# A change to a kernel

A Trainium2 kernel in raw Bass. Each change is traced through the code before it is run; then its result is given, and at the end why.

## The inputs

From the reference program:

~~~python
D_MODEL = 1024
BATCH = 1
SEQ = 256
DEPTH = 1
HEAD_DIM = 64
SB_HEADS = (D_MODEL // 2) // HEAD_DIM
DIFF_HEADS = (D_MODEL // 2) // (2 * HEAD_DIM)
SB_WIDTH = SB_HEADS * HEAD_DIM
DIFF_WIDTH = DIFF_HEADS * 2 * HEAD_DIM
MIX_WIDTH = SB_WIDTH + DIFF_WIDTH
IN_WIDTH = 3 * MIX_WIDTH
D_FF = -(-8 * D_MODEL // (3 * 256)) * 256
Q_BLOCK = 128
ROPE_THETA = 10000.0
NORM_EPS = 1e-6
SUBLN_EPS = 1e-5
DEPTH_2 = 2
N_Q_HEADS = 8
N_KV_HEADS = 2
Q_PER_KV = N_Q_HEADS // N_KV_HEADS
WINDOW = 128
ATTN_BLOCK = 128
ATTN_Q_WIDTH = N_Q_HEADS * HEAD_DIM
ATTN_KV_WIDTH = N_KV_HEADS * HEAD_DIM
N_RET_HEADS = 8
RET_KEY_DIM = 32
RET_VAL_DIM = 64
RET_CHUNK = 128
RET_QK_WIDTH = N_RET_HEADS * RET_KEY_DIM
RET_V_WIDTH = N_RET_HEADS * RET_VAL_DIM
D_FF_DENSE = 2816
N_EXPERTS = 8
TOP_K = 2
D_FF_EXPERT = 1408
N_DENSE_LAYERS = (DEPTH_2 + 1) // 2
N_MOE_LAYERS = DEPTH_2 // 2
IN_WIDTH_2 = sum(IN_SIZES)
DEEPNORM_ALPHA = (2 * DEPTH_2) ** 0.25
DEEPNORM_BETA = (8 * DEPTH_2) ** -0.25
def setup_inputs(seed=0):
    out = dict(first_inputs(seed))
    for name, value in second_inputs(seed + 1).items():
        if name != "x":
            out[name + "_2"] = value
    return out
def setup_inputs(seed=0):
    import zlib
    import numpy as np
    out = dict(_drawn_inputs(seed))
    spreads = {}
    factors = {'diff_q_norm_g': 4.317,
     'diff_k_norm_g': 5.42,
     'lambda_q1': 55.884,
     'lambda_k2': 2.822,
     'diff_subln_g': 4.792,
     'ffn_norm_g': 4.291,
     'ln_emb_g_2': 2.692,
     'ln_emb_b_2': 2.697,
     'b_gate_2': 52.355,
     'sink_logits_2': 61.75,
     'decay_fwd_2': 21.896,
     'decay_bwd_2': 22.016,
     'w_o_attn_2': 2.729,
     'router_b_2': 52.558}
    for name, (base, spread) in spreads.items():
        noise = np.random.default_rng([zlib.crc32(name.encode()), seed]).standard_normal(out[name].shape)
        drawn = base * np.exp(spread * noise) if base else spread * noise
        out[name] = jnp.asarray(drawn.astype(out[name].dtype))
    for name, factor in factors.items():
        out[name] = (out[name] * factor).astype(out[name].dtype)
    return out
~~~

## The kernel

This version passes the check below. Parts that the changes do not touch are left out, as marked.

~~~python
import math
from contextlib import ExitStack
import numpy as np
import concourse.bass as bass
from concourse import mybir
F32 = mybir.dt.float32
F32R = mybir.dt.float32r
U32 = mybir.dt.uint32
ALU = mybir.AluOpType
ACT = mybir.ActivationFunctionType
AX = mybir.AxisListType
P = 128
T = 256
TT = T // P
D = 1024
KT = D // P
F_DENSE = 2816
F_EXPERT = 1408
EXPERTS = 8
# ... lines 20 to 22 left out
FT_DENSE = F_DENSE // P
FT_EXPERT = F_EXPERT // P
RING = 3
UNIT = 2048
# ... lines 27 to 30 left out
ALPHA = 4 ** 0.25
# ... lines 32 to 34 left out
U_MIX = [U_FFN1 + 33, U_FFN1 + 33 + 27 + 33]
# ... lines 36 to 39 left out
EXPERT_UNITS = [(kind, c, half) for c in range(3) for kind in "GU" for half in range(2)] + \
    [("D", c, part) for part in range(3) for c in range(2)]
PER_EXPERT = len(EXPERT_UNITS)
RAW_MOE = 2 * RING
W_MOE = RING + 1
FT = F_EXPERT // P
def unit_width(m):
    kind, c, part = EXPERT_UNITS[m % PER_EXPERT]
# ... lines 48 to 57 left out
ORDER1 = [("unit", 0), ("unit", 1), ("sb_z", 0), ("unit", 2), ("unit", 3), ("unit", 4), ("sb_cum", 0),
          ("unit", 5), ("unit", 6), ("sb_pv", 0), ("sb_z", 1), ("unit", 7), ("unit", 8),
          ("sb_cum", 1), ("rot", 0), ("unit", 9), ("sb_pv", 1), ("rot", 1), ("unit", 10), ("unit", 11), ("d_t", 0), ("d_s", 0),
# ... lines 61 to 69 stand in the diff
          ("unit", 17), ("ret_norm", 0), ("ret_s", 6), ("ret_pv", 5), ("ret_s", 7), ("unit", 18), ("ret_pv", 6),
# ... lines 71 to 76 stand in the diff
    c = np.arange(P, dtype=np.float32)[None, :]
# ... lines 78 to 103 left out
def two_blocks(nc, A, const_dram, out):
    with ExitStack() as ctx:
# ... lines 106 to 110 left out
        w_hi = sb("w_hi", [P, RING, UNIT], F32R)
        w_lo = sb("w_lo", [P, RING, UNIT], F32R)
        xt_hi = sb("xt_hi", [P, KT, T], F32R)
        xt_lo = sb("xt_lo", [P, KT, T], F32R)
        mt_hi = sb("mt_hi", [P, KT, T], F32R)
        mt_lo = sb("mt_lo", [P, KT, T], F32R)
        h_hi_t = sb("h_hi_t", [P, 2, T], F32R)
        h_lo_t = sb("h_lo_t", [P, 2, T], F32R)
        zeros = sb("zeros", [P, 512], F32R)
        x = sb("x", [P, TT, D])
        gb = sb("gb", [P, 2, D])
        const = sb("const", list(CONST_TABLE.shape))
        small = sb("small", [P, 768])
        scr_at = nc.sbuf_base + (-nc.sbuf_base) % 32
        scr = sb("scr", [P, 16896])
        ps = ctx.enter_context(nc.psum_tensor("ps", [P, 8, 512], F32))
# ... lines 127 to 147 left out
        normed = area(14848, TT, D)
# ... lines 149 to 160 left out
        y_hi = over("y_hi", scr_at, 10240 + 2 * FT * P, 1024)
        y_lo = over("y_lo", scr_at, 11264 + 2 * FT * P, 1024)
        silu_m = area(15872, 512)
        hid_m = const[:, 512:1024]
        pick_now = [h_hi_t[:, 0, :], h_lo_t[:, 0, :]]
# ... lines 166 to 177 left out
        qaT, kaT, va = area(0, 4, T), area(1024, 2, T), area(1536, TT, P)
        qrT, krT, vr = area(1792, 2, T), area(2304, 2, T), area(2816, TT, 512)
        sg = area(3840, 2, TT, 512)
        gates = area(5888, TT, 2048)
        decay = area(9984, 8, 2, T)
# ... lines 183 to 191 left out
        mv = tiny(24, 4).rearrange("p (t s) -> p t s", t=TT)
        ms = tiny(28, 2)
        rstd = tiny(30, 2)
        ss = tiny(32, 32)
# ... lines 196 to 227 left out
        hi_ready, lo_ready, unit_used = sem("hi_ready"), sem("lo_ready"), sem("unit_used")
        evacuated = [sem("evacuated0"), sem("evacuated1")]
        silu_ready, hid_ready, hid_hi = sem("silu_ready"), sem("hid_ready"), sem("hid_hi")
        acc_done = sem("acc_done")
        silued, hid_rows, hid_turned = sem("silued"), sem("hid_rows"), sem("hid_turned")
        hid_hi_m, hid_pair = sem("hid_hi_m"), sem("hid_pair")
# ... lines 234 to 239 left out
        gb_landed, gb_used = sem("gb_landed"), sem("gb_used")
        var_ready, rstd_ready = sem("var_ready"), sem("rstd_ready")
        rows_ready, rows_turned, xt_hi_ready, xt_ready = sem("rows_ready"), sem("rows_turned"), sem("xt_hi_ready"), sem("xt_ready")
        zeroed = sem("zeroed")
        stored = sem("stored")
        S = {}
        def ev(name):
            if name not in S:
                S[name] = sem(name)
            return S[name]
# ... lines 250 to 257 left out
        def wait_evacuated(eng, q):
            eng.wait_ge(evacuated[q % 2], q // 2 + 1)
# ... lines 260 to 264 left out
        def _(sp):
# ... lines 266 to 285 left out
            def load_square(u, w, c):
                v = k_major(w)
                load(u, u % RING, v[:, 0:4, c:c + 256], v[:, 4:8, c:c + 256])
            def load_wide(u, w, c, k=0):
                v = k_major(w)
                load(u, u % RING, v[:, k:k + 2, c:c + 512], v[:, k + 2:k + 4, c:c + 512])
# ... lines 292 to 298 left out
            for n, (_, c) in list(enumerate(IN1))[1:]:
                load_square(U_IN1 + n, A["w_in"][0], c)
            for n in range(4):
# ... lines 302 to 311 stand in the diff
                    load_wide(U_MIX[l] + 21 + n, A["w_o_ret_2"][l], n * 512)
                for n in range(4):
                    load_wide(U_MIX[l] + 23 + n, A["w_out_2"][l], n // 2 * 512, n % 2 * 4)
                if l == 0:
                    load_ffn(U_FFN2, A["ffn_w1_2"][0], A["ffn_w3_2"][0], A["ffn_w2_2"][0])
            def load_moe(m, e):
                kind, c, part = EXPERT_UNITS[m % PER_EXPERT]
# ... lines 319 to 332 left out
                dst = raw_moe[m % RAW_MOE][:, 0:rows * width].rearrange("p (k n) -> p k n", n=width)
# ... lines 334 to 348 left out
                        load_spill(k + 1)
# ... lines 350 to 358 stand in the diff
                return v.rearrange("(a n) -> a n", a=1).partition_broadcast(P) if len(v.shape) == 1 else v.partition_broadcast(P)
            norms = [(A["attn_norm_g"][0], None), (A["ffn_norm_g"][0], None),
# ... lines 361 to 373 left out
            pool.wait_ge(unit_used, 2)
            for i, name in enumerate(("lambda_q1", "lambda_k1", "lambda_q2", "lambda_k2")):
                pool.dma_start(lam4[:, i, :], row(A[name][0], 64)).then_inc(small1_landed, 16)
            pool.dma_start(gq[:, 0, :], row(A["diff_q_norm_g"][0], 64)).then_inc(small1_landed, 16)
            pool.dma_start(gq[:, 1, :], row(A["diff_k_norm_g"][0], 64)).then_inc(small1_landed, 16)
            pool.dma_start(gsub, row(A["diff_subln_g"][0], P)).then_inc(small1_landed, 16)
# ... lines 380 to 386 stand in the diff
                load_norm(3 + 2 * l)
                if l == 0:
                    pool.dma_start(rw_raw[:, :].rearrange("p (k n) -> p k n", n=8), k_major(A["router_w_2"][0])).then_inc(ev("router_landed"), 16)
                    pool.dma_start(rb, row(A["router_b_2"][0], 8)).then_inc(ev("router_landed"), 16)
                for n in range(4):
# ... lines 392 to 394 left out
                    pool.dma_start(b_row, row(A["b_gate_2"][l, n * 512:(n + 1) * 512], 512)).then_inc(ev("b_row"), 16)
# ... lines 396 to 402 stand in the diff
            load_norm(6)
# ... lines 404 to 411 left out
        def _(act):
# ... lines 413 to 427 left out
            def take_turned(n, t, half):
                act.wait_ge(rows_turned, 4 * n + 2 * t + half + 1)
                A_(xt_hi[:, 4 * half:4 * half + 4, t * P:(t + 1) * P],
                   ps[:, 2 + 2 * t + half, :].rearrange("p (k s) -> p k s", k=4), ACT.Copy).then_inc(xt_hi_ready, 1)
            def norm(n, turned=True):
                fetch_table(ACT.Sqrt)
# ... lines 434 to 441 stand in the diff
                act.wait_ge(var_ready, 1)
                A_(rstd[:, 0:1], ms[:, 0:1], ACT.Sqrt).then_inc(rstd_ready, 1)
                act.wait_ge(x_landed[1], 16)
                A_(normed[:, 1, :], x[:, 1, :], ACT.Square, accum_out=ss[:, 0:1]).then_inc(ev("second_squared"), 1)
                act.wait_ge(ev("first_half"), 16)
                A_(w_hi[:, 0, 0:1024], raw[:, 0, 0:1024], ACT.Copy).then_inc(ev("first_hi"), 1)
# ... lines 448 to 526 left out
            def ffn_pair(u, s0, h, count):
                for j in range(2):
                    act.wait_ge(unit_used, u + j + 1)
                    A_(silu_t[:, j, :], ps[:, (s0[1] + j) % 2, 0:T], ACT.Silu).then_inc(silu_ready, 1)
                    act.wait_ge(hid_ready, h + j + 1)
                    A_(h_hi_t[:, j, :], hid[:, j, :], ACT.Copy).then_inc(hid_hi, 1)
                    split_hi(u + j + RING, (s0[0] + j) % RING, count[j])
                split_hi(u + 2 + RING, (s0[0] + 2) % RING, count[2])
# ... lines 535 to 542 left out
            def mixer(l):
                U, Q = U_MIX[l], Q_MIX[l]
                def evac_wide(n):
                    done = [evacuated[(Q + n - 1 + t) % 2] for t in range(TT)]
                    for t in range(TT):
# ... lines 548 to 577 stand in the diff
# ... lines 578 to 581 left out
                def log_decay(_):
# ... lines 583 to 713 left out
        def _(dve):
            link = Chain(dve, dve_step)
            TTo, TS, STT, CP = nc.vector.tensor_tensor, nc.vector.tensor_scalar, nc.vector.scalar_tensor_tensor, nc.vector.tensor_copy
            def split_lo(u, slot):
                dve.wait_ge(hi_ready, u + 1)
                TTo(w_lo[:, slot, :], raw[:, slot, :], w_hi[:, slot, :].bitcast(F32), ALU.subtract).then_inc(lo_ready, 1)
# ... lines 720 to 722 left out
            def low_of(dst_lo, dst_hi, bank, wait_for, count, done):
                dve.wait_ge(wait_for, count)
# ... lines 725 to 732 stand in the diff
                        last = part_stats(t, c)
                    link(last)
                    link(nc.vector.bn_aggr(mv[:, t, :], stats[:, t, :, :]))
                    if rms:
                        link(TTo(ms[:, t:t + 1], mv[:, t, 0:1], mv[:, t, 0:1], ALU.mult))
# ... lines 738 to 763 stand in the diff
                TS(ss[:, 0:groups], ss[:, 0:groups], 1.0 / width, eps, ALU.mult, ALU.add).then_inc(ev("group_var"), 1)
# ... lines 765 to 768 left out
            def take_low(t, half):
                dve.wait_ge(xt_hi_ready, 2 * t + half + 1)
# ... lines 771 to 773 left out
            def first_norm():
# ... lines 775 to 779 left out
                TS(ms[:, 0:1], ms[:, 0:1], mv[:, 0, 1:2], RMS_EPS, ALU.add, ALU.add).then_inc(var_ready, 1)
                dve.wait_ge(gb_landed, 16)
                dve.wait_ge(x_landed[1], 16)
                for t in range(TT):
                    if t:
                        dve.wait_ge(ev("second_squared"), 1)
# ... lines 786 to 799 stand in the diff
# ... lines 800 to 918 left out
            def ffn_pair(u, s0, h, last=False):
                for j in range(2):
                    bank = (s0[1] + j) % 2
                    dve.wait_ge(silu_ready, h + j + 1)
                    up = ps[:, bank, T:2 * T]
                    TTo(hid[:, j, :], up, silu_t[:, j, :], ALU.mult).then_inc(hid_ready, 1)
                    dve.wait_ge(hid_hi, h + j + 1)
                    TTo(h_lo_t[:, j, :], hid[:, j, :], h_hi_t[:, j, :].bitcast(F32), ALU.subtract).then_inc(evacuated[bank], 1)
                    split_lo(u + j + RING, (s0[0] + j) % RING)
                if not last:
# ... lines 929 to 935 stand in the diff
            def ffn(u0, q0, h0):
                pairs = FT_DENSE // 2
# ... lines 938 to 943 left out
            def mixer(l):
                U, Q = U_MIX[l], Q_MIX[l]
                def unit(n):
                    if n in (12, 14, 16, 18):
                        c = (n - 12) // 2
                        dve.wait_ge(ev("b_row"), 16 * (4 * l + c + 1))
                        for t in range(TT):
# ... lines 951 to 957 stand in the diff
                def log_decay(_):
                    dve.wait_ge(ev("lg_exp"), l + 1)
                    TS(lg_t[:, 2, :], lg_t[:, 1, :], 1.0, None, ALU.add).then_inc(ev("lg_one"), 1)
# ... lines 961 to 968 left out
                def decays(n):
                    dve.wait_ge(ev("decay_exp"), 4 * l + (n + 1) % 4 + 1)
                    on = table("ahead_on").rearrange("p (d i) -> p d i", d=2)
                    two = decay[:, 2 * n:2 * n + 2]
# ... lines 973 to 1087 left out
            norm(4, ready=add_acc(1, ALPHA), after=U_MIX[1] - 1)
            dve.wait_ge(ev("router_hi"), 1)
# ... lines 1090 to 1096 stand in the diff
                last = nc.vector.max(top8[:, t, :], logit[:, t, :])
# ... lines 1098 to 1131 left out
            def split_moe(m):
                if m >= PER_EXPERT * PASSES:
                    return
                s, width = m % W_MOE, unit_width(m)
# ... lines 1136 to 1141 left out
            def find_spills():
                link(TS(spill_tmp[:, 0, :], count_f, SLOTS + 0.5, None, ALU.is_gt))
                link(CP(spill_tmp[:, 1, :], spill_tmp[:, 0, :]))
                a, b = 1, 2
                for step in (1, 2, 4):
                    CP(spill_tmp[:, b, 0:step], spill_tmp[:, a, 0:step])
                    link(TTo(spill_tmp[:, b, step:], spill_tmp[:, a, step:], spill_tmp[:, a, 0:EXPERTS - step], ALU.add))
# ... lines 1149 to 1154 stand in the diff
                    last = CP(spill_in[:, t, 2, :], gate8[:, 0, t, :])
                link(last)
                for t in range(TT):
                    last = TTo(spill_of[:, t], spill_in[:, t].unsqueeze(2).to_broadcast([P, 3, SPILLS, EXPERTS]),
                               spill_on.unsqueeze(1).to_broadcast([P, 3, SPILLS, EXPERTS]), ALU.mult)
                link(last)
                link(nc.vector.tensor_reduce(spill_qty, spill_of, AX.X, ALU.add))
                TTo(spill_of[:, 0, 0], spill_on, count_f.unsqueeze(1).to_broadcast([P, SPILLS, EXPERTS]), ALU.mult)
                link(TTo(spill_of[:, 0, 1], spill_on, table("slot")[:, 0:EXPERTS].unsqueeze(1).to_broadcast([P, SPILLS, EXPERTS]), ALU.mult))
                link(nc.vector.tensor_reduce(spill_two, spill_of[:, 0, 0:2], AX.X, ALU.add))
                CP(spill[:, :], spill_two.rearrange("p a k -> p (a k)")).then_inc(ev("spill_ready"), 1)
            def pick_spills():
                for t in range(TT):
                    CP(spill_told[:, t, :, 0], table("token")[:, t:t + 1].to_broadcast([P, SPILLS]))
                    CP(spill_told[:, t, :, 1], spill_qty[:, t, 2, :])
                    for k in range(SPILLS):
                        last = TS(spill_pick[:, t, k, :], table("slot")[:, 0:P], spill_qty[:, t, 0, k:k + 1], spill_qty[:, t, 1, k:k + 1],
                                  ALU.is_equal, ALU.mult)
                last.then_inc(ev("spill_picks"), 1)
# ... lines 1174 to 1177 left out
            def expert(e):
# ... lines 1179 to 1201 left out
                split_moe(m + 8)
# ... lines 1203 to 1209 stand in the diff
                    take_rows(e + 1, 0, 2)
                gate_up(1)
# ... lines 1212 to 1220 stand in the diff
                split_moe(m + 15)
# ... lines 1222 to 1233 left out
            for half in range(2):
# ... lines 1235 to 1253 stand in the diff
            def product(dst, a_hi, a_lo, b_hi, b_lo, start, stop):
                MM(dst, a_hi, b_hi, start=start, stop=False)
                MM(dst, a_hi, b_lo, start=False, stop=False)
                return MM(dst, a_lo, b_hi, start=False, stop=stop)
            def weights_still(s, col, dst, xh=xt_hi, xl=xt_lo, step=256, fresh=None):
                for k in range(KT):
                    if fresh is not None and k % 4 == 0:
                        pe.wait_ge(xt_ready, 4 * fresh + 3 + k // 4 if fresh else 2 + k // 2)
                    if fresh == 0 and k == 4:
                        pe.wait_ge(lo_ready, 1)
                    w = slice(k * step + col, k * step + col + P)
                    last = product(dst, w_hi[:, s, w], w_lo[:, s, w], xh[:, k, :], xl[:, k, :], k == 0, k == KT - 1)
                return last
            def tokens_still(s, t, dst, xh=xt_hi, xl=xt_lo, k0=0, nk=KT, step=256, col=0, width=256, start=True, stop=True):
                for k in range(nk):
                    w = slice(k * step + col, k * step + col + width)
                    tok = slice(t * P, (t + 1) * P)
                    last = product(dst, xh[:, k0 + k, tok], xl[:, k0 + k, tok], w_hi[:, s, w], w_lo[:, s, w], start and k == 0, stop and k == nk - 1)
                return last
            def begin(u, q):
                pe.wait_ge(lo_ready, u + 1)
                if q >= 2:
# ... lines 1276 to 1283 stand in the diff
            def turn_four(src, done):
                for k in range(4):
                    for t in range(TT):
                        last = TR(ps[:, 2 + k // 2, k % 2 * T + t * P:k % 2 * T + (t + 1) * P], src[:, t, k * P:(k + 1) * P], ident)
                    if k % 2:
                        last.then_inc(done, 1)
            pe.wait_ge(ev("ident_landed"), 16)
            turn_rows(0, normed)
            def unit1(n):
# ... lines 1293 to 1297 left out
                for c in range(2):
                    dst = ps[:, n % 2, c * 256:(c + 1) * 256]
# ... lines 1300 to 1387 left out
            def wo(n):
# ... lines 1389 to 1392 left out
                for t in range(TT):
                    for k in range(KT // 2 if n < 2 else 0, KT):
                        w = slice(k * 256, k * 256 + 256)
                        tok, s = slice(t * P, (t + 1) * P), u % RING
# ... lines 1397 to 1400 left out
                last.then_inc(unit_used, 1)
            tasks = {"unit": unit1, "sb_z": sb_z, "sb_cum": sb_cum, "sb_pv": sb_pv, "rot": lambda n: None, "d_t": d_t,
                     "d_s": d_s, "d_p": lambda n: None, "d_x": d_x, "d_pv": d_pv, "d_rows": lambda n: None, "d_norm": d_norm,
# ... lines 1404 to 1410 stand in the diff
                    pe.wait_ge(evacuated[bank], half_q[j])
                    weights_still(s, 0, ps[:, bank, 0:T], step=P, fresh=fresh if j == 0 else None)
                    for k in range(KT):
# ... lines 1414 to 1481 stand in the diff
                    for i in range(4):
# ... lines 1483 to 1487 left out
                def gqa_t(g):
# ... lines 1489 to 1494 left out
                def gqa_pv(g):
# ... lines 1496 to 1503 left out
                def gqa_out(_):
                    pe.wait_ge(ev("attn_rows"), l + 1)
# ... lines 1506 to 1512 stand in the diff
                    else:
# ... lines 1514 to 1516 left out
                        last = MM(ps[:, 2 + h % 2, k * T:(k + 1) * T], krT[r, h // 4, k * P:(k + 1) * P], qrT[r, h // 4, :], start=True, stop=True)
# ... lines 1518 to 1524 stand in the diff
                    pe.wait_ge(ev("r_weights"), n + 1)
                    e = slice(h * 64, h * 64 + 64)
# ... lines 1527 to 1566 left out
# ... lines 1567 to 1573 stand in the diff
                         "gqa_rows": nothing, "gqa_out": gqa_out, "ret_s": ret_s, "ret_pv": ret_pv, "sigmoid": nothing,
# ... lines 1575 to 1611 left out
            def turn_gathered(e, half, bank):
                place, count = rows_place(e)
                pe.wait_ge(rows_gathered[place], 16 * count)
                for k in range(4):
# ... lines 1616 to 1628 stand in the diff
                more = e + 1 < PASSES
                xh, xl = ([v[:, k * P:(k + 1) * P] for k in range(KT)] for v in (xg_hi[e % 2], xg_lo[e % 2]))
                def rows(p):
                    kind, c, half = EXPERT_UNITS[p]
# ... lines 1633 to 1662 left out
                def down(p):
                    _, c, part = EXPERT_UNITS[p]
                    s = (e * PER_EXPERT + p) % W_MOE
                    first, n = DOWN_TILES[part]
                    pe.wait_ge(lo_ready, u + p + 1)
                    pe.wait_ge(hid_pair, 3 * e + part + 1)
                    if c and part == 0:
                        pe.wait_ge(hid_rows, 3 * e + 3)
                    for j in range(n):
                        at = (first + j) * P
                        w = slice(j * 512, (j + 1) * 512)
                        last = product(ps[:, 3 - 2 * c, :], h_hi_m[:, at:at + P], h_lo_m[:, at:at + P], wh_moe[s][:, w], wl_moe[s][:, w],
                                       part == 0 and j == 0, part == 2 and j == n - 1)
                    last.then_inc(unit_used, 1)
# ... lines 1677 to 1684 left out
# ... lines 1685 to 1696 stand in the diff
# ... lines 1697 to 1704 left out
                if more:
                    pe.wait_ge(hid_pair, 3 * e + 2)
# ... lines 1707 to 1709 left out
                down(14)
                down(15)
# ... lines 1712 to 1722 stand in the diff
# ... lines 1723 to 1728 left out
            def spilled(k):
                n = pe.value_load(spill[0:1, k:k + 1], min_val=0, max_val=T)
                with pe.If(n > SLOTS):
                    expert(EXPERTS + k)
                    if k + 1 < SPILLS:
# ... lines 1734 to 1742 stand in the diff
# ... lines 1743 to 1760 left out
~~~

## The check

Each version is built for the chip and then run in the instruction-level simulator with its race detector on. The run must end, and the outputs must be finite and agree with the reference within bounds. A version can fail by a data race, a semaphore race, a deadlock, NaN or inf, wrong values, a read of memory that it has not written, or a refusal by the build. The simulator fills memory that was never written with NaN and refuses most reads of bytes that still belong to an earlier tile. The race detector takes semaphore waits and drains, with what follows from them, as order. Queue order serves between TensorE's matmuls and transposes, except in the row-tile case below; on another engine it does not order a compute instruction's write after an earlier compute instruction's read, whatever the distance. It also counts as data races, when nothing orders them, two engines on one PSUM bank and 32-partition quadrant, reads included; two matmuls from different row tiles of one tiling mode into one bank and quadrant; and two Pool instructions in which different Q7 cores both read or both write the same 16 partitions, the cores being counted from each operand's start partition. A wait on an engine's compute instruction covers its earlier compute instructions. Most reads of SBUF or PSUM bytes last written under another tensor's name are refused, padding included.

## Change 1, to the kernel above

~~~diff
--- before.py
+++ after.py
@@ -61,9 +61,9 @@
           ("d_s", 1), ("wo_half", 0), ("d_p", 0), ("d_x", 0), ("d_p", 1), ("d_pv", 0), ("d_x", 1), ("d_pv", 1),
           ("d_rows", 0), ("wo_half", 1), ("d_norm", 0),
           ("wo", 0), ("wo", 1), ("wo", 2), ("wo", 3)]
-ORDER2 = [("unit", 0), ("unit", 1), ("log_decay", 0), ("unit", 2), ("gqa_s", 0), ("unit", 3), ("unit", 4),
-          ("gqa_t", 0), ("unit", 5), ("decay", 3), ("unit", 6), ("gqa_s", 1), ("gqa_pv", 0), ("unit", 7), ("unit", 8),
-          ("gqa_t", 1), ("unit", 9), ("unit", 10), ("gqa_pv", 1), ("gqa_rows", 0), ("unit", 11), ("gqa_out", 0),
+ORDER2 = [("unit", 0), ("unit", 1), ("unit", 2), ("unit", 3), ("log_decay", 0), ("unit", 4), ("gqa_s", 0), ("unit", 5),
+          ("decay", 3), ("unit", 6), ("gqa_t", 0), ("unit", 7), ("gqa_s", 1), ("gqa_pv", 0), ("unit", 8), ("unit", 9),
+          ("gqa_t", 1), ("unit", 10), ("gqa_pv", 1), ("gqa_rows", 0), ("unit", 11), ("gqa_out", 0),
           ("decay", 0), ("unit", 12), ("ret_s", 0), ("decay", 1), ("ret_s", 1), ("unit", 13), ("ret_pv", 0), ("ret_s", 2),
           ("decay", 2), ("unit", 14), ("ret_pv", 1), ("ret_s", 3), ("unit", 15), ("ret_pv", 2), ("ret_s", 4),
           ("sigmoid", 0), ("ret_pv", 3), ("ret_mean", 0), ("unit", 16), ("ret_var", 0), ("ret_s", 5), ("ret_pv", 4),
@@ -71,6 +71,8 @@
           ("sigmoid", 1), ("ret_pv", 7), ("ret_mean", 1), ("ret_t", 0), ("ret_var", 1), ("ret_norm", 1), ("ya", 0), ("ya", 1),
           ("ya_out", 0), ("ret_t", 1), ("next", 19), ("ya_out", 1), ("next", 20), ("yr", 0), ("next", 21), ("yr", 1),
           ("merge", 0), ("merge", 1), ("next", 22), ("out", 0), ("out", 1), ("out", 2), ("out", 3)]
+MIX_COLS = [1792, 1792, 0, 256, 512, 768, 1024, 1280, 1280] + [2304 + (n - 9) // 2 * 512 for n in range(9, 19)]
+PAIRS = [0, 7, 9, 11, 13, 15, 17, 23, 25]
 CONSTS = {}
 def constants():
     p = np.arange(P, dtype=np.float32)[:, None]
@@ -302,10 +304,11 @@
                 load_square(U_WO + n, A["w_o"][0], n * 256)
             load_ffn(U_FFN1, A["w_gate"][0], A["w_up"][0], A["w_down"][0])
             for l in range(2):
-                for n in range(5):
-                    load_square(U_MIX[l] + n, A["w_in_2"][l], n * 256)
-                for n in range(5, 19):
-                    load_wide(U_MIX[l] + n, A["w_in_2"][l], (n - 5) // 2 * 512 + 1280, (n - 5) % 2 * 4)
+                for n, c in enumerate(MIX_COLS):
+                    if 2 <= n < 7:
+                        load_square(U_MIX[l] + n, A["w_in_2"][l], c)
+                    else:
+                        load_wide(U_MIX[l] + n, A["w_in_2"][l], c, 0 if n in PAIRS else 4)
                 for n in range(2):
                     load_wide(U_MIX[l] + 19 + n, A["w_o_attn_2"][l], n * 512)
                 for n in range(2):
@@ -350,9 +353,11 @@
             sp.wait_ge(ev("spill_ready"), 1)
             load_spill(0)
             for t in range(TT):
-                sp.wait_ge(rows_ready, 2 * 6 + t + 1)
-                sp.dma_start(out[0, t * P:(t + 1) * P, :], x[:, t, :]).then_inc(stored, 16)
-            sp.wait_ge(stored, 16 * TT)
+                for half in range(2):
+                    c = slice(half * 512, half * 512 + 512)
+                    sp.wait_ge(rows_ready, 4 * 6 + 2 * t + half + 1)
+                    sp.dma_start(out[0, t * P:(t + 1) * P, c], x[:, t, c]).then_inc(stored, 16)
+            sp.wait_ge(stored, 16 * 2 * TT)
         @block.gpsimd
         def _(pool):
             def row(v, n):
@@ -380,7 +385,7 @@
             load_norm(1)
             load_norm(2)
             for l in range(2):
-                pool.wait_ge(rows_ready, 2 * (2 + 2 * l) + 2)
+                pool.wait_ge(rows_ready, 4 * (2 + 2 * l) + 4)
                 pool.dma_start(sink, row(A["sink_logits_2"][l], 8)).then_inc(ev("mix_small"), 16)
                 pool.dma_start(lg_t[:, 0, 0:8], row(A["decay_fwd_2"][l], 8)).then_inc(ev("mix_small"), 16)
                 pool.dma_start(lg_t[:, 0, 8:16], row(A["decay_bwd_2"][l], 8)).then_inc(ev("mix_small"), 16)
@@ -396,7 +401,7 @@
                 if l == 0:
                     load_norm(4)
             for t in range(TT):
-                pool.wait_ge(rows_ready, 2 * 5 + t + 1)
+                pool.wait_ge(rows_ready, 4 * 5 + 2 * t + 2)
                 pool.dma_start(x_dram[t * P:(t + 1) * P, :], x[:, t, :]).then_inc(x_stored[t], 16)
             for t in range(TT):
                 pool.wait_ge(x_stored[t], 16)
@@ -434,8 +439,7 @@
                 for t in range(TT):
                     act.wait_ge(var_ready, 2 * n + t + 1)
                     A_(rstd[:, t:t + 1], ms[:, t:t + 1], ACT.Sqrt).then_inc(rstd_ready, 1)
-                if turned:
-                    for t in range(TT):
+                    if turned:
                         for half in range(2):
                             take_turned(n, t, half)
             def first_norm():
@@ -548,30 +552,30 @@
                         if t:
                             act.wait_ge(unit_used, U + n + 1)
                         else:
-                            act.wait_ge(ev("first_rows"), 9 * l + (n - 4) // 2)
+                            act.wait_ge(ev("first_rows"), 9 * l + PAIRS.index(n - 1) + 1)
                         src = ps[:, (Q + n - 1 + t) % 2, :]
-                        if n == 6:
+                        if n == 8:
                             A_(vr[:, t, :], src, ACT.Copy).then_inc(done[t], 1)
                         else:
-                            A_(sg[:, (n - 8) // 2, t, :], src, ACT.Silu).then_inc(done[t], 1)
+                            A_(sg[:, n // 10, t, :], src, ACT.Silu).then_inc(done[t], 1)
                 def unit(n):
                     src = ps[:, (Q + n) % 2, :]
                     two = src.rearrange("p (t c) -> p t c", t=2)
-                    if n in (6, 8, 10):
+                    if n in (1, 8, 10):
                         evac_wide(n)
                     else:
                         act.wait_ge(unit_used, U + n + 1)
                     done = evacuated[(Q + n) % 2]
-                    if n < 2:
-                        A_(qaT[:, 2 * n:2 * n + 2, :], two, ACT.Copy).then_inc(done, 1)
-                    elif n == 2:
+                    if n in (2, 3):
+                        A_(qaT[:, 2 * n - 4:2 * n - 2, :], two, ACT.Copy).then_inc(done, 1)
+                    elif n == 4:
                         for half in range(2):
                             for head in range(2):
                                 A_(kaT[64 * half:64 * half + 64, head, :], src[64 * head:64 * head + 64, 0:T], ACT.Copy)
                         A_(va, src[:, T:2 * T].rearrange("p (t c) -> p t c", t=2), ACT.Copy).then_inc(done, 1)
-                    elif n == 3:
+                    elif n == 5:
                         A_(qrT, two, ACT.Copy).then_inc(done, 1)
-                    elif n == 4:
+                    elif n == 6:
                         A_(krT, two, ACT.Copy, scale=32 ** -0.5).then_inc(done, 1)
                     split_next(U + n)
                 def sigmoid(c):
@@ -725,8 +729,8 @@
                 TTo(dst_lo, ps[:, bank, :].rearrange("p (k t) -> p k t", k=2), dst_hi.bitcast(F32), ALU.subtract).then_inc(done, 1)
             def part_stats(t, c):
                 return nc.vector.bn_stats(stats[:, t, c, :], x[:, t, c * 512:(c + 1) * 512])
-            def norm(n, rms=False, turned=True, ready=None, begun=0, between=None, after=None):
-                for t in range(TT):
+            def norm(n, rms=False, turned=True, ready=None, begun=0, after=None):
+                def head(t):
                     if ready is not None:
                         ready(t)
                     for c in range(begun, 2):
@@ -738,26 +742,36 @@
                         TS(ms[:, t:t + 1], ms[:, t:t + 1], mv[:, t, 1:2], RMS_EPS, ALU.add, ALU.add).then_inc(var_ready, 1)
                     else:
                         TS(ms[:, t:t + 1], mv[:, t, 1:2], LN_EPS, None, ALU.add).then_inc(var_ready, 1)
-                dve.wait_ge(gb_landed, 16 * (n + 1 + max(n - 1, 0)))
-                for t in range(TT):
+                def tail(t):
+                    halves = [slice(0, 512), slice(512, D)]
                     dve.wait_ge(rstd_ready, 2 * n + t + 1)
                     link(nc.vector.reciprocal(rstd[:, t:t + 1], rstd[:, t:t + 1]))
                     if rms:
-                        STT(normed[:, t, :], x[:, t, :], rstd[:, t:t + 1], gb[:, 0, :], ALU.mult, ALU.mult).then_inc(rows_ready, 1)
+                        for c in halves:
+                            STT(normed[:, t, c], x[:, t, c], rstd[:, t:t + 1], gb[:, 0, c], ALU.mult, ALU.mult).then_inc(rows_ready, 1)
                     else:
-                        link(STT(x[:, t, :], x[:, t, :], mv[:, t, 0:1], gb[:, 0, :], ALU.subtract, ALU.mult))
-                        STT(x[:, t, :], x[:, t, :], rstd[:, t:t + 1], gb[:, 1, :], ALU.mult, ALU.add).then_inc(rows_ready, 1)
-                dve.wait_ge(rows_ready, 2 * (n + 1))
+                        for c in halves:
+                            last = STT(x[:, t, c], x[:, t, c], mv[:, t, 0:1], gb[:, 0, c], ALU.subtract, ALU.mult)
+                        link(last)
+                        for c in halves:
+                            STT(x[:, t, c], x[:, t, c], rstd[:, t:t + 1], gb[:, 1, c], ALU.mult, ALU.add).then_inc(rows_ready, 1)
+                def lows(t):
+                    for half in range(2):
+                        dve.wait_ge(xt_hi_ready, 4 * n + 2 * t + half + 1)
+                        k, s = slice(4 * half, 4 * half + 4), slice(t * P, (t + 1) * P)
+                        TTo(xt_lo[:, k, s], ps[:, 2 + 2 * t + half, :].rearrange("p (k s) -> p k s", k=4),
+                            xt_hi[:, k, s].bitcast(F32), ALU.subtract).then_inc(xt_ready, 1)
+                head(0)
+                dve.wait_ge(gb_landed, 16 * (n + 1 + max(n - 1, 0)))
+                tail(0)
+                head(1)
+                if turned:
+                    lows(0)
+                tail(1)
+                if turned:
+                    lows(1)
+                dve.wait_ge(rows_ready, 4 * (n + 1))
                 CP(ms[:, 0:1], rstd[:, 0:1]).then_inc(gb_used, 1)
-                if between is not None:
-                    between()
-                if turned:
-                    for t in range(TT):
-                        for half in range(2):
-                            dve.wait_ge(xt_hi_ready, 4 * n + 2 * t + half + 1)
-                            k, s = slice(4 * half, 4 * half + 4), slice(t * P, (t + 1) * P)
-                            TTo(xt_lo[:, k, s], ps[:, 2 + 2 * t + half, :].rearrange("p (k s) -> p k s", k=4),
-                                xt_hi[:, k, s].bitcast(F32), ALU.subtract).then_inc(xt_ready, 1)
                 if after is not None:
                     split_next(after)
             def group_rstd(n, eps, width, groups):
@@ -786,14 +800,15 @@
                         TS(ms[:, 1:2], ss[:, 0:1], 1.0 / D, RMS_EPS, ALU.mult, ALU.add).then_inc(var_ready, 1)
                     dve.wait_ge(rstd_ready, t + 1)
                     link(nc.vector.reciprocal(rstd[:, t:t + 1], rstd[:, t:t + 1]))
-                    STT(normed[:, t, :], x[:, t, :], rstd[:, t:t + 1], gb[:, 0, :], ALU.mult, ALU.mult).then_inc(rows_ready, 1)
+                    for c in (slice(0, 512), slice(512, D)):
+                        STT(normed[:, t, c], x[:, t, c], rstd[:, t:t + 1], gb[:, 0, c], ALU.mult, ALU.mult).then_inc(rows_ready, 1)
                 take_low(0, 0)
                 dve.wait_ge(ev("first_hi"), 1)
                 TTo(w_lo[:, 0, 0:1024], raw[:, 0, 0:1024], w_hi[:, 0, 0:1024].bitcast(F32), ALU.subtract).then_inc(ev("first_lo"), 1)
                 take_low(1, 0)
                 take_low(0, 1)
                 take_low(1, 1)
-                dve.wait_ge(rows_ready, 2)
+                dve.wait_ge(rows_ready, 4)
                 CP(ms[:, 0:1], rstd[:, 0:1]).then_inc(gb_used, 1)
                 dve.wait_ge(hi_ready, 1)
                 TTo(w_lo[:, 0, 1024:2048], raw[:, 0, 1024:2048], w_hi[:, 0, 1024:2048].bitcast(F32), ALU.subtract).then_inc(lo_ready, 1)
@@ -929,7 +944,10 @@
                     split_lo(u + 2 + RING, (s0[0] + 2) % RING)
             def add_acc(n, alpha):
                 def tile(t):
-                    dve.wait_ge(acc_done, n + 1)
+                    if t:
+                        dve.wait_ge(unit_used, U_MIX[n])
+                    else:
+                        dve.wait_ge(acc_done, n + 1)
                     v = x[:, t, :].rearrange("p (c n) -> p c n", c=2)
                     link(STT(v, v, alpha, ps[:, 2 + 2 * t:4 + 2 * t, :], ALU.mult, ALU.add))
                 return tile
@@ -951,7 +969,7 @@
                             if t:
                                 dve.wait_ge(unit_used, U + n + 1)
                             else:
-                                dve.wait_ge(ev("first_rows"), 9 * l + (n - 4) // 2)
+                                dve.wait_ge(ev("first_rows"), 9 * l + PAIRS.index(n - 1) + 1)
                             bank = (Q + n - 1 + t) % 2
                             TTo(gates[:, t, c * 512:(c + 1) * 512], ps[:, bank, :], b_row, ALU.add).then_inc(evacuated[bank], 1)
                     split_next(U + n)
@@ -1090,7 +1108,7 @@
             TTo(rw_lo[:, :], rw_raw[:, :], rw_hi[:, :].bitcast(F32), ALU.subtract).then_inc(ev("router_split"), 1)
             norm(5, begun=1, ready=mixer(1), after=U_MOE - 1)
             dve.wait_ge(xt_ready, 4 * 6)
-            CP(ms[:, 0:1], ms[:, 1:2]).then_inc(ev("routing"), 1)
+            CP(ss[:, 0:1], ms[:, 1:2]).then_inc(ev("routing"), 1)
             dve.wait_ge(ev("logit_turned"), 1)
             link(TTo(logit, ps[:, 3, 32:48].rearrange("p (t n) -> p t n", t=TT), rb.unsqueeze(1).to_broadcast([P, TT, 8]), ALU.add))
             for t in range(TT):
@@ -1149,6 +1167,8 @@
                     a, b = b, a
                 for k in range(SPILLS):
                     last = STT(spill_on[:, k, :], spill_tmp[:, a, :], k + 1.0, spill_tmp[:, 0, :], ALU.is_equal, ALU.mult)
+                link(last)
+            def sum_spills():
                 for t in range(TT):
                     TS(spill_in[:, t, 0, :], rank8[:, t, :], -float(SLOTS), None, ALU.add)
                     CP(spill_in[:, t, 1, :], sel8[:, 0, t, :])
@@ -1203,7 +1223,7 @@
                 take_hidden(0)
                 pick_tokens()
                 split_moe(m + 9)
-                if e == 1:
+                if e == 3:
                     place_spills()
                 split_moe(m + 10)
                 if more:
@@ -1212,9 +1232,8 @@
                 split_moe(m + 11)
                 split_moe(m + 12)
                 take_hidden(1)
-                if e == 0:
-                    find_spills()
-                    pick_spills()
+                if e < 3:
+                    (find_spills, sum_spills, pick_spills)[e]()
                 split_moe(m + 13)
                 split_moe(m + 14)
                 gate_up(2)
@@ -1235,19 +1254,23 @@
                 take_rows(0, half, 2 + half)
             for e in range(EXPERTS):
                 expert(e)
+            def add_moe(count, alpha):
+                dve.wait_ge(ev("scattered"), count)
+                for t in range(TT):
+                    v = x[:, t, :].rearrange("p (c n) -> p c n", c=2)
+                    STT(v, v, alpha, ps[:, 4 + 2 * t:6 + 2 * t, :], ALU.mult, ALU.add).then_inc(ev("added"), 1)
+                dve.wait_ge(ev("added"), 2 * count)
             def spilled(k):
                 n = dve.value_load(spill[0:1, k:k + 1], min_val=0, max_val=T)
                 with dve.If(n > SLOTS):
                     expert(EXPERTS + k)
+                    add_moe(k + 2, 1.0)
                     if k + 1 < SPILLS:
                         spilled(k + 1)
             dve.wait_ge(ev("spill_ready"), 1)
+            add_moe(1, ALPHA)
             spilled(0)
-            def add_moe(t):
-                dve.wait_ge(ev("moe_done"), 1)
-                v = x[:, t, :].rearrange("p (c n) -> p c n", c=2)
-                link(STT(v, v, ALPHA, ps[:, 4 + 2 * t:6 + 2 * t, :], ALU.mult, ALU.add))
-            norm(6, turned=False, ready=add_moe)
+            norm(6, turned=False)
         @block.tensor
         def _(pe):
             MM, TR = nc.tensor.matmul, nc.tensor.transpose
@@ -1276,8 +1299,9 @@
                     wait_evacuated(pe, q - 2)
             def turn_rows(n, rows):
                 for t in range(TT):
-                    pe.wait_ge(rows_ready, 2 * n + t + 1)
                     for k in range(KT):
+                        if k % 4 == 0:
+                            pe.wait_ge(rows_ready, 4 * n + 2 * t + k // 4 + 1)
                         last = TR(ps[:, 2 + 2 * t + k // 4, k % 4 * P:(k % 4 + 1) * P], rows[:, t, k * P:(k + 1) * P], ident)
                         if k % 4 == 3:
                             last.then_inc(rows_turned, 1)
@@ -1404,7 +1428,7 @@
                      "wo_half": wo_half, "wo": wo}
             for name, n in ORDER1:
                 tasks[name](n)
-            def ffn_pair(u, s0, half_q, fresh=None):
+            def ffn_pair(u, s0, half_q, fresh=None, closes=False):
                 for j in range(2):
                     s, bank = (s0[0] + j) % RING, (s0[1] + j) % 2
                     pe.wait_ge(lo_ready, u + j + 1)
@@ -1414,68 +1438,85 @@
                         w = slice(1024 + k * P, 1024 + (k + 1) * P)
                         last = product(ps[:, bank, T:2 * T], w_hi[:, s, w], w_lo[:, s, w], xt_hi[:, k, :], xt_lo[:, k, :], k == 0, k == KT - 1)
                     last.then_inc(unit_used, 1)
-                if fresh is not None:
-                    clear_acc()
                 s = (s0[0] + 2) % RING
                 pe.wait_ge(lo_ready, u + 3)
-                for j in range(2):
-                    pe.wait_ge(evacuated[(s0[1] + j) % 2], half_q[j] + 1)
+                def down(j, t):
+                    tok = slice(t * P, (t + 1) * P)
+                    for c in range(2):
+                        w = slice(j * 1024 + c * 512, j * 1024 + (c + 1) * 512)
+                        last = product(ps[:, 2 + 2 * t + c, :], h_hi_t[:, j, tok], h_lo_t[:, j, tok], w_hi[:, s, w], w_lo[:, s, w],
+                                       fresh is not None and j == 0, closes and j == 1)
+                    return last
+                if closes:
+                    for j in range(2):
+                        pe.wait_ge(evacuated[(s0[1] + j) % 2], half_q[j] + 1)
                     for t in range(TT):
-                        tok = slice(t * P, (t + 1) * P)
-                        for c in range(2):
-                            w = slice(j * 1024 + c * 512, j * 1024 + (c + 1) * 512)
-                            dst = ps[:, 2 + 2 * t + c, :]
-                            MM(dst, h_hi_t[:, j, tok], w_hi[:, s, w], start=False, stop=False)
-                            MM(dst, h_hi_t[:, j, tok], w_lo[:, s, w], start=False, stop=False)
-                            last = MM(dst, h_lo_t[:, j, tok], w_hi[:, s, w], start=False, stop=False)
-                last.then_inc(unit_used, 1)
-            def clear_acc():
-                pe.wait_ge(zeroed, 1)
-                for b in range(4):
-                    MM(ps[:, 2 + b, :], zeros[:, 0:P], zeros[:, :], start=True, stop=False)
-            def close_acc():
-                for b in range(4):
-                    last = MM(ps[:, 2 + b, :], zeros[:, 0:P], zeros[:, :], start=False, stop=True)
-                last.then_inc(acc_done, 1)
+                        for j in range(2):
+                            last = down(j, t)
+                        if t == 0:
+                            last.then_inc(acc_done, 1)
+                    last.then_inc(unit_used, 1)
+                else:
+                    for j in range(2):
+                        pe.wait_ge(evacuated[(s0[1] + j) % 2], half_q[j] + 1)
+                        for t in range(TT):
+                            last = down(j, t)
+                    last.then_inc(unit_used, 1)
             def ffn(u0, q0, fresh):
+                pairs = FT_DENSE // 2
                 ffn_pair(u0, (u0, q0), [(q0 + j) // 2 for j in range(2)], fresh)
-                with pe.Fori(1, FT_DENSE // 2) as i:
+                with pe.Fori(1, pairs - 1) as i:
                     ffn_pair(u0 + i * 3, (u0, q0), [i + (q0 + j) // 2 for j in range(2)])
-                close_acc()
+                ffn_pair(u0 + 3 * (pairs - 1), (u0, q0), [pairs - 1 + (q0 + j) // 2 for j in range(2)], closes=True)
             turn_rows(1, normed)
             ffn(U_FFN1, Q_FFN1, 1)
             turn_rows(2, x)
             def mixer(l):
                 U, Q = U_MIX[l], Q_MIX[l]
-                def wide_unit(n, part):
+                def wide_part(n, part, t):
                     u, q = U + n, Q + n - part
                     pe.wait_ge(lo_ready, u + 1)
+                    if part == 0:
+                        wait_evacuated(pe, q + t - 2)
+                    return tokens_still(u % RING, t, ps[:, (q + t) % 2, :], k0=4 * part, nk=4, step=512, width=512,
+                                        start=part == 0, stop=part == 1)
+                def wide_unit(n, part):
                     for t in range(TT):
-                        if part == 0:
-                            wait_evacuated(pe, q + t - 2)
-                        last = tokens_still(u % RING, t, ps[:, (q + t) % 2, :], k0=4 * part, nk=4, step=512, width=512,
-                                            start=part == 0, stop=part == 1)
+                        last = wide_part(n, part, t)
                         if part and t == 0:
                             last.then_inc(ev("first_rows"), 1)
                     last.then_inc(unit_used, 1)
+                def by_rows(n, fresh=None):
+                    for t in range(TT):
+                        for part in range(2):
+                            if fresh is not None:
+                                pe.wait_ge(xt_ready, 4 * fresh + 2 * t + part + 1)
+                            last = wide_part(n + part, part, t)
+                            if part and t == 0:
+                                last.then_inc(ev("first_rows"), 1)
+                            if t:
+                                last.then_inc(unit_used, 1)
                 def unit(n):
                     u, q = U + n, Q + n
                     s = u % RING
-                    if n >= 5:
-                        wide_unit(n, (n - 5) % 2)
+                    if n == 0:
+                        by_rows(0, fresh=2 + 2 * l)
+                    if n < 2:
+                        return
+                    if n >= 7:
+                        wide_unit(n, 0 if n in PAIRS else 1)
                         return
                     begin(u, q)
-                    if n == 2:
+                    if n == 4:
                         weights_still(s, 0, ps[:, q % 2, 0:T])
                         for t in range(TT):
                             last = tokens_still(s, t, ps[:, q % 2, T + t * P:T + (t + 1) * P], col=P, width=P)
                     else:
                         for c in range(2):
-                            dst = ps[:, q % 2, c * 256:(c + 1) * 256]
-                            last = weights_still(s, c * P, dst, fresh=2 + 2 * l if n == 0 else None)
+                            last = weights_still(s, c * P, ps[:, q % 2, c * 256:(c + 1) * 256])
                     last.then_inc(unit_used, 1)
                 def gqa_s(g):
-                    for q in range(3):
+                    for q in (2, 3, 4):
                         wait_evacuated(pe, Q + q)
                     if g:
                         pe.wait_ge(ev("g_probsT"), 2 * l + g)
@@ -1506,7 +1547,7 @@
                     turn_four(attn, ev("attn_turned"))
                 def ret_s(h):
                     n = 8 * l + h
-                    for q in (3, 4):
+                    for q in (5, 6):
                         wait_evacuated(pe, Q + q)
                     if h < 2:
                         pe.wait_ge(ev("attn_mt"), 2 * l + 2)
@@ -1518,7 +1559,7 @@
                     last.then_inc(ev("r_scores"), 1)
                 def ret_pv(h):
                     n = 8 * l + h
-                    for q in (5, 6):
+                    for q in (7, 8):
                         wait_evacuated(pe, Q + q)
                     if h == 4:
                         pe.wait_ge(ev("ret_centred"), 2 * l + 1)
@@ -1567,7 +1608,10 @@
                 def out_unit(n):
                     if n == 0:
                         pe.wait_ge(ev("merged_xt"), 4 * l + 4)
-                    wide_unit(23 + n, n % 2)
+                    if n < 2:
+                        wide_unit(23 + n, n % 2)
+                    elif n == 2:
+                        by_rows(25)
                 def nothing(n):
                     pass
                 tasks = {"unit": unit, "log_decay": nothing, "decay": nothing, "gqa_s": gqa_s, "gqa_t": gqa_t, "gqa_pv": gqa_pv,
@@ -1616,13 +1660,13 @@
                     d = half * 512 + k * P
                     last = TR(ps[:, bank, k * P:(k + 1) * P], x_rows[place][:, d:d + P], ident)
                 last.then_inc(x_turned, 1)
-            def scatter(e, c):
+            def scatter(e, c, stop=False):
                 pe.wait_ge(y_ready, 2 * e + c + 1)
                 pe.wait_ge(pick_ready, e + 1)
                 for t in range(TT):
                     tok, v, dst = slice(t * P, (t + 1) * P), slice(c * 512, c * 512 + 512), ps[:, 4 + 2 * t + c, :]
-                    MM(dst, pick_now[e % 2][:, tok], y_hi[:, v], start=False, stop=False)
-                    last = MM(dst, pick_now[e % 2][:, tok], y_lo[:, v], start=False, stop=False)
+                    MM(dst, pick_now[e % 2][:, tok], y_hi[:, v], start=e >= EXPERTS, stop=False)
+                    last = MM(dst, pick_now[e % 2][:, tok], y_lo[:, v], start=False, stop=stop)
                 return last
             def expert(e):
                 u = U_MOE + e * PER_EXPERT
@@ -1685,12 +1729,12 @@
                 rows(4)
                 turn_hidden(0)
                 rows(5)
-                if e == 1:
+                if e == 3:
                     tell_spills()
                 rows(6)
                 if more:
                     pe.wait_ge(hid_pair, 3 * e + 1)
-                    if e == 1:
+                    if e == 3:
                         pe.wait_ge(ev("slots_ready"), 3)
                     turn_gathered(e + 1, 0, 2)
                 rows(7)
@@ -1712,11 +1756,13 @@
                 down(16)
                 down(17)
                 if e >= EXPERTS - 1:
-                    for c in range(2):
-                        scatter(e, c)
+                    if e >= EXPERTS:
+                        pe.wait_ge(ev("added"), 2 * (e - EXPERTS) + 2)
+                    scatter(e, 0, stop=True)
+                    scatter(e, 1, stop=True).then_inc(ev("scattered"), 1)
             def tell_spills():
                 pe.wait_ge(ev("spill_picks"), 1)
-                pe.wait_ge(hid_pair, 3 * 1 + 1)
+                pe.wait_ge(hid_pair, 3 * 3 + 1)
                 for k in range(SPILLS):
                     for t in range(TT):
                         last = MM(ps[:, 2, 2 * k:2 * k + 2], spill_pick[:, t, k, :], spill_told[:, t, k, :], start=t == 0, stop=t == 1)
@@ -1734,9 +1780,6 @@
                         spilled(k + 1)
             pe.wait_ge(ev("spill_ready"), 1)
             spilled(0)
-            for b in range(4):
-                last = MM(ps[:, 4 + b, :], zeros[:, 0:P], zeros[:, :], start=False, stop=True)
-            last.then_inc(ev("moe_done"), 1)
 _INS = ["x", "attn_norm_g", "w_in", "diff_q_norm_g", "diff_k_norm_g", "lambda_q1", "lambda_k1", "lambda_q2",
         "lambda_k2", "diff_subln_g", "w_o", "ffn_norm_g", "w_gate", "w_up", "w_down", "ln_emb_g_2", "ln_emb_b_2",
         "w_in_2", "b_gate_2", "sink_logits_2", "decay_fwd_2", "decay_bwd_2", "w_o_attn_2", "w_o_ret_2", "w_out_2",
~~~

### Trace

1. Hunks in order.
- ORDER2: reorders units 0-10, `log_decay`, `decay 3` and the gqa tasks.
- MIX_COLS/PAIRS and sp loads: new column order.
- Output: four half-row DMAs on `stored`.
- Pool and PE `rows_ready` thresholds: four per norm.
- ACT norm: `take_turned` inside the t loop.
- ACT units: `sg`, `vr`, `qaT`, `kaT`, `qrT`, `krT` renumbered.
- DVE norm: head/tail/lows; `between` gone.
- `first_norm`: halves.
- `add_acc`: t=1 waits `unit_used`.
- `routing` CP goes to `ss`.
- Spill work spread over e=0,1,2, placed at e=3.
- `add_moe`: semaphores `scattered`, `added`.
- PE: ffn without `clear_acc`/`close_acc`, `by_rows`, scatter flags, `moe_done` gone.

2. Columns. MIX_COLS has 2+5+2+10 = 19 entries. n=0,1 load 1792 (formerly n=7,8, `sg[0]`); n=2..6 load 0..1024; n=7,8 load 1280 (`vr`); n=9,10 load 2304 (`sg[1]`); n=11 loads 2816, as (11-5)//2*512+1280 gave. ACT: n=1 writes `sg[:, 0]` because 1//10=0, n=10 writes `sg[:, 1]`, n=8 writes `vr`. Unit 4 (column 512) feeds `kaT`/`va`, 5 `qrT`, 6 `krT`. Every label agrees.

3. Pair counts. PAIRS has nine entries, matching `9 * l`. n=12 gives index(11)+1 = 4, old (12-4)//2 = 4. n=1 gives 1, n=8 gives 2, n=10 gives 3; output pairs give 8 and 9. The output units keep their numbers.

4. `by_rows(0, fresh=2+2l)`. t=0 part 0 uses u=U, q=Q; part 1 uses u=U+1 and q=Q+1-1=Q, the same bank. t=1 uses bank (Q+1)%2. `unit_used` rises after t=1 part 0 (U+1) and t=1 part 1 (U+2). Can slot U be overwritten early? Its last reader is t=1 part 0, whose completion carries the increment, and the Trainium skill's TensorE page says matmuls complete in program order. Waits on `xt_ready` are 4f+1..4f+4; `lows(t)` produces exactly t0h0, t0h1, t1h0, t1h1. `weights_still` with fresh waits 4f+3 for k<4 and 4f+4 for the rest, still right. Splits of U and U+1 come from the pair before, since RING is 3. Unit 2 begins after evacuation of Q, unit 3 after Q+1.

5. `by_rows(25)`. t=1 part 0 waits evacuation of Q+24; U+26 is split by the step following U+23. It needs no later evacuation, so no cycle shows.

6. Reordered attention. `gqa_s` waits Q+2, 3, 4, all evacuated by ACT units before its own `gqa_s 0`. PE unit 5 needs `lo_ready` U+6, from the split after unit 2. `ret_s` waits 5, 6; `ret_pv` waits 7, 8. `sg` spans 3840..5888, apart from `qaT`, `kaT`, `va`, `qrT`, `krT`, `vr`, `gates` and `decay`. Could a gqa scratch share `sg[0]`, now written at unit 1? The old order wrote it at unit 8 between `gqa_s 1` and `gqa_t 1`, so scratch live there was already separate. The scratch definitions are left out.

7. Norm handshake. DVE: head(0), tail(0), head(1), lows(0), tail(1), lows(1). ACT: sqrt 0, turned 0, sqrt 1, turned 1. ACT's turned 0 needs PE, which needs `rows_ready` 4n+1 and 4n+2 from tail(0). lows(0) needs `xt_hi_ready` 4n+2; tail(1) needs `rstd_ready` 2n+2, which ACT reaches after turned 0, with head(1) already done. No cycle. In tail, `link(last)` after both halves orders the second pair of STTs. `gb_used` comes after `rows_ready` 4(n+1), so `gb` is free.

8. Banks. After the FFN, head(1) reads banks 4, 5 while PE transposes t=0 into 2, 3. PE reaches 4, 5 only at `rows_ready` 4n+3, after head(1). ACT reads a bank after `rows_turned`, DVE after `xt_hi_ready`. Distinct or ordered.

9. FFN flags. Pair 0, j=0: each of banks 2..5 gets `start=True` on its first matmul, 512 columns wide; the PSUM page says this clears the whole bank's bits for the quadrants written and overwrites. DVE's `lows` readers are done at `xt_ready` 4f+4. Fori(1, 10) covers 1..9, and the peeled pair is 10: eleven pairs, 33 units. The closing pair finishes t=0 (banks 2, 3) with `acc_done`, then t=1 with `unit_used` = U_FFN+33 = `U_MIX[n]`; U_MIX[1] is U_MIX[0]+27+33. `half_q` is 10+(q0+j)//2, consistent.

10. The removed `pe.wait_ge(zeroed, 1)`: `zeros` presumably remains for the MoE clear of banks 4..7. That clear and the writer of `zeros` are left out. If written by DVE or ACT, later waits on that engine cover it; otherwise a race could remain. Unresolved.

11. `routing` CP. With lows now before `CP(ms[:, 0:1], rstd...)`, a second write to `ms[:, 0:1]` would be unordered: `xt_ready` 24 covers only lows. The new target `ss[:, 0:1]` avoids that. Its source `ms[:, 1:2]` was written before `rstd_ready`, which DVE waited on.

12. Spills. `find_spills` ends in `link(last)`, so `spill_on` is ready at e=1; `spill_qty` is linked before e=2; picks exist before PE's e=3 wait. `hid_pair` 3*3+1 = 10 is take_hidden(0) of e=3, ahead of `place_spills`. PE guards bank 2 with `slots_ready` 3 at e=3, in the same place as before. Buffer placement and Pool's wait for the spilled rows are left out.

13. `add_moe`. scatter(7) ends with `scattered`=1; DVE adds twice, `added`=2, and waits 2. A spilled expert 8 scatters only after `added` 2, with `start=True` as the first matmul in each bank, then `scattered`=2; DVE adds with 1.0 and waits 4. Expert 9 waits 4. The sum ALPHA*x+acc7+acc8 is right. Is `c=0` covered by the increment on `c=1`? Yes, same in-order engine. Untaken branches need no further counts.

14. Output. `rows_ready` 25..28 match t, half; each final half is written by the incrementing STT. `stored` reaches 64 before the end. Pool's `x_dram` wait 4*5+2t+2 covers both halves of t.

15. Weighing. No printed line shows a fault. The riskiest change is `by_rows` combined with the interleaved norm, closed by `pe.wait_ge(xt_ready, 4 * fresh + 2 * t + part + 1)` and lows' order. Residual doubt lies in the unseen `zeroed` order, spill buffer lifetimes and Pool's gather order. The forecast is a pass.

Verdict before the run: it passes the check (chance of passing: 77 in 100).

### Result

The version passed the check. It also gave the right result on a Trainium2 chip.

## Why change 1 passed

A near version failed with a data race:

~~~text
RaceCondition: Single-core race (core 0)
WRITE(small) without proper synchronization with prior op WRITE(small) which is DVE instruction #671, but this WRITE is only synchronized with DVE instructions through #670.
Prior Instruction I-4071 : DVE TensorCopy wait:S[rows_ready]>=24 out=[dt.float32@small_set+28:[[768, 128], [1, 1]]] in=[dt.float32@small_set+30:[[768, 128], [1, 1]]]  update:S[gb_used]++1
Current Instruction I-4075 : DVE TensorCopy wait:S[xt_ready]>=24 out=[dt.float32@small_set+28:[[768, 128], [1, 1]]] in=[dt.float32@small_set+29:[[768, 128], [1, 1]]]  update:S[routing]++1
~~~

From that version to this one (the hunks that bear on the fault; 3 others are left out):

~~~diff
--- before.py
+++ after.py
@@ -1109,5 +1109,5 @@
             norm(5, begun=1, ready=mixer(1), after=U_MOE - 1)
             dve.wait_ge(xt_ready, 4 * 6)
-            CP(ms[:, 0:1], ms[:, 1:2]).then_inc(ev("routing"), 1)
+            CP(ss[:, 0:1], ms[:, 1:2]).then_inc(ev("routing"), 1)
             dve.wait_ge(ev("logit_turned"), 1)
             link(TTo(logit, ps[:, 3, 32:48].rearrange("p (t n) -> p t n", t=TT), rb.unsqueeze(1).to_broadcast([P, TT, 8]), ALU.add))
~~~

The easiest place to break was the marker copy before routing. In the new `norm`, `lows(1)` runs before `CP(ms[:, 0:1], rstd[:, 0:1])`, so `dve.wait_ge(xt_ready, 4 * 6)` covers the DVE instructions up to the last low part and not that copy. In the kernel before the change, the copy stood ahead of the low parts, so the same wait covered it.

The near version still wrote `CP(ms[:, 0:1], ms[:, 1:2])`. Its message names the pair: I-4071 writes `small_set+28` and bumps `gb_used`. I-4075 writes `small_set+28` after `S[xt_ready]>=24`. That wait reaches DVE #670, and the earlier write is #671. The rule, from the message and the check, is that a DVE write after a DVE write of the same bytes needs a wait or an explicit drain covering the first.

The passing line is `CP(ss[:, 0:1], ms[:, 1:2])`. `ss` is `tiny(32, 32)`, apart from `ms` at 28 and `rstd` at 30. `ms[:, 1:2]` was written before the low parts, so the same wait covers its writer.

The 3 hunks left out above are marked as not bearing on the fault. Elsewhere in change 1, the MoE adds have their own order: `dve.wait_ge(ev("added"), 2 * count)` on DVE, and `pe.wait_ge(ev("added"), 2 * (e - EXPERTS) + 2)` before a restart with `start=e >= EXPERTS`.

The trace in hindsight. The forecast was right. Step 11 decided it: it named the second write to `ms[:, 0:1]`, saw that `xt_ready` 24 covers only the low parts, and closed it with `ss[:, 0:1]`. The near run shows exactly that race. Step 15 ranked `by_rows` as riskiest, while the near run failed at step 11's place. Steps 6, 10 and 12 leaned on left-out lines: the scratch beside `sg`, the writer and clear behind `zeroed`, and the spill buffers with Pool's gather. The pass settles these for the simulator on the run's inputs. Whether that run took a spilled branch is not shown.

To carry over. When work is moved ahead of a small marker copy on VectorE, recheck every later wait that used to cover the copy through that work, and look for a second write to the copy's destination.
